# A change to a kernel

A Trainium2 kernel in raw Bass. Each change is traced through the code before it is run; then its result is given, and at the end why.

## The inputs

From the reference program:

~~~python
D_MODEL = 1024
BATCH = 1
SEQ = 2048
DEPTH = 2
DEC_BATCH = 8
DEC_SEQ = 1
PAST_LEN = 4096
PAGE_SIZE = 128
HEAD_DIM = 64
GROUP_W = D_MODEL // 4
CONV_W = GROUP_W
CONV_K = 3
RWKV_W = GROUP_W
RWKV_HEADS = RWKV_W // HEAD_DIM
LORA_W = 64
LORA_A = 64
RWKV_SHIFT_W = 3 * RWKV_W + LORA_W + LORA_A
MLA_HEADS = GROUP_W // HEAD_DIM
Q_RANK = 256
KV_RANK = 128
NOPE_DIM = 64
ROPE_DIM = 32
V_DIM = HEAD_DIM
MLA_W = MLA_HEADS * V_DIM
N_MEM = 256
MEM_HEADS = 4
MEM_W = MEM_HEADS * HEAD_DIM
D_MIX = CONV_W + RWKV_W + MLA_W + MEM_W
IN_SPLITS = (CONV_W, CONV_W, CONV_W, CONV_W, RWKV_SHIFT_W, RWKV_W, Q_RANK, KV_RANK, ROPE_DIM, MLA_W, MEM_W, MEM_W)
D_IN = 4 * CONV_W + RWKV_SHIFT_W + RWKV_W + Q_RANK + KV_RANK + ROPE_DIM + MLA_W + 2 * MEM_W
RWKV_SPLITS = (RWKV_W, RWKV_W, RWKV_W, LORA_W, LORA_A)
Q_BLOCK = 128
RMS_EPS = 1e-6
LNX_EPS = 64e-5
ROPE_BASE = 10000.0
DECAY_SCALE = 0.6065306597
MLA_SCALE = (NOPE_DIM + ROPE_DIM) ** -0.5
NEG_INF = -1e30
~~~

The reference program's inputs, by name, type and shape:

~~~text
x_prompt: float32 [1, 2048, 1024]
x_sample: float32 [8, 1, 1024]
cache_ckv: float32 [2, 320, 128, 128]
cache_krope: float32 [2, 320, 128, 32]
cache_mem_k: float32 [2, 8, 256, 4, 64]
cache_mem_v: float32 [2, 8, 256, 4, 64]
state_conv: float32 [2, 8, 2, 256]
state_rwkv_shift: float32 [2, 8, 896]
state_rwkv: float32 [2, 8, 4, 64, 64]
page_table: int32 [8, 32]
mem_prompt: float32 [1, 256, 1024]
pre_norm_g: float32 [2, 1024]
post_norm_g: float32 [2, 1024]
w_in: float32 [2, 1024, 3360]
w_out: float32 [2, 1024, 1024]
conv_w: float32 [2, 3, 256]
rwkv_mu: float32 [2, 896]
rwkv_w0: float32 [2, 256]
rwkv_w2: float32 [2, 64, 256]
rwkv_a0: float32 [2, 256]
rwkv_a2: float32 [2, 64, 256]
rwkv_k_k: float32 [2, 256]
rwkv_k_a: float32 [2, 256]
rwkv_r_k: float32 [2, 4, 64]
rwkv_lnx_g: float32 [2, 256]
rwkv_lnx_b: float32 [2, 256]
mla_q_norm_g: float32 [2, 256]
mla_w_uq: float32 [2, 256, 384]
mla_kv_norm_g: float32 [2, 128]
mla_w_uk: float32 [2, 128, 4, 64]
mla_w_uv: float32 [2, 128, 4, 64]
mem_norm_g: float32 [2, 1024]
w_mem_k: float32 [2, 1024, 256]
w_mem_v: float32 [2, 1024, 256]
~~~

## The kernel

This version passes the check below. Parts that the changes do not touch are left out, as marked.

~~~python
from contextlib import ExitStack
import concourse.bass as bass
import numpy as np
from concourse import mybir
F32 = mybir.dt.float32
BF16 = mybir.dt.bfloat16
I32 = mybir.dt.int32
ALU = mybir.AluOpType
ACT = mybir.ActivationFunctionType
AX = mybir.AxisListType.X
MULT, ADD, SUB, POW, MAX, MIN = ALU.mult, ALU.add, ALU.subtract, ALU.pow, ALU.max, ALU.min
P = 128
D = 1024
KD = D // P
L = 2
S = 2048
NS = 8
T = 256
NB = S // T
IT = NB + 1
C = 64
HD = 64
NH = 4
PAST, PAGE, NPHYS = 4096, 128, 320
NPG = PAST // PAGE
R, RD, NOPE = 128, 32, 64
NM = 256
# ... lines 28 to 47 left out
VECS = [("conv", 6), ("mu", 7), ("w0", 2), ("a0", 2), ("kk", 2), ("ka", 2), ("rk", 2),
        ("lg", 2), ("lb", 2), ("qn", 2), ("kn", 1), ("mn", 8)]
VOFF, _o = {}, 0
for _n, _c in VECS:
    VOFF[_n] = _o
    _o += _c
NVEC = _o
# ... lines 55 to 97 left out
    def __init__(self, l, block, m=None, e=None):
        self.m, self.e = m, e
        self.l, self.block, self.prompt = l, block, block is not None
        self.px = l * IT + block + 1 if self.prompt else l * IT
# ... lines 102 to 110 left out
        self.last = self.prompt and block + 1 == NB
        self.bank = 0 if self.last else 4
        self.fast = bool(block)
        self.fp = l * (NB - 1) + block - 1 if self.fast else None
class Sig:
    def __init__(self, ctx, nc, name, n, base=0):
        self.h, self.n, self.base = ctx.enter_context(nc.semaphore(name)), n, base
    def at(self, it, k):
        return it * self.n + (k + self.base)
def build_program(nc, a):
    ctx = ExitStack()
    with ctx:
# ... lines 123 to 125 left out
        def sig(name, n, base=0):
            s = Sig(ctx, nc, name, n, base)
            if base:
                begun.append(s)
            return s
# ... lines 131 to 134 left out
        hT = sb("hT", [P, KD, T + NS])
        sproj = sb("sproj", [P, NTILES, NS])
        mix = sb("mix", [P, 8, T])
        pr = sb("pr", [P, 7, T + 1])
# ... lines 139 to 145 left out
        kv = sb("kv", [P, 8192 + 4096])
        memKT = sb("memKT", [P, 2, NM])
        memV = sb("memV", [P, 2, 256])
        wuq = sb("wuq", [P, 2, NH, P])
        wukn = sb("wukn", [P, 256])
        wukT = sb("wukT", [64, NH, R])
        wuv = sb("wuv", [P, 256])
        w2a2 = sb("w2a2", [P, 256])
        vecrow = sb("vecrow", [NVEC, P])
        vec = sb("vec", [P, NVEC])
        postg = sb("postg", [P, D])
        cs = sb("cs", [NOPE + RD, 2, T])
        xin = sb("xin", [P, 2, D])
        st = sb("st", [P, 48]); xsum = sb("xsum", [P, 16])
# ... lines 160 to 175 left out
        shs = sb("shs", [P, 7, NS]); cvs = sb("cvs", [P, 2, NS, 2]); raw = sb("raw", [P, 7, NS])
# ... lines 177 to 179 left out
        smix = sb("smix", [P, 8, NS]); sck = sb("sck", [P, NS]); smq = sb("smq", [P, 2, NS])
# ... lines 181 to 185 left out
        PP = [ctx.enter_context(nc.psum_tensor(f"bank{i}", [P, 512], F32)) for i in range(8)]
# ... lines 187 to 191 left out
        xn = swaa[:, :, :].rearrange("p a t -> p (a t)")
# ... lines 193 to 216 left out
        junk = mix[:, :, :].rearrange("p k t -> p (k t)")
        Q96f = Q96[:, :, :].rearrange("p h t -> p (h t)")
        fst = Q96f[:, 0:5 * P]
        shn = Q96f[0:NS, 0:896]
        cvn = qr[0:2 * NS, 0, :]
        memx = hT[:, :, :].rearrange("p k t -> p (k t)")[:, 0:2 * D].rearrange("p (j d) -> p j d", j=2)
        xfirst = kv[:, 4096:6144].rearrange("p (j d) -> p j d", j=2)
        memT = kv[:, 8192:10240].rearrange("p (k n) -> p k n", k=KD)
# ... lines 225 to 242 left out
        woutd = [wout[:, 0, :], wout[:, 1, :]] + [winf[:, i * D:(i + 1) * D] for i in range(4)] \
# ... lines 244 to 248 left out
        def small(o, k, rows=slice(0, P)):
# ... lines 250 to 257 left out
        ssab = kv[:, 7680 + 424:7680 + 440]
        cko, krs = kv[0:NS, 5632:5760], kv[0:NS, 5760:5792]
        T1f, T2f, T3f = (t[:, :, :].rearrange("p a t -> p (a t)") for t in (T1, T2, T3))
        def K(name, n=None, m=P):
            w = dict(CONSTS)[name] if n is None else n
            return cst[0:m, COFF[name]:COFF[name] + w]
        def V(name, i=0, n=1):
            return vec[:, VOFF[name] + i:VOFF[name] + i + n]
        def mx(B):
            return mix if B.prompt else smix
        ident, bones, ones = K("ident"), K("bones"), K("ones")
# ... lines 269 to 272 left out
        s_const = sig("const_loaded", 0)
        s_lvl = sig("layer_vectors_loaded", 16 * (len(VECS) + 1))
        s_lw = sig("layer_weights_loaded", 16 * 9)
        s_mtl = sig("memory_tokens_loaded", 16)
        s_mw = sig("memory_weights_loaded", 32)
        s_vt = sig("vectors_transposed", 1)
# ... lines 279 to 285 stand in the diff
        s_fp = sig("prompt_states_turned", 1)
        s_fpr = sig("prompt_states_read", 1)
        s_x = sig("x_loaded", 64)
        s_xf = sig("first_rows", 16)
# ... lines 290 to 293 left out
        s_xn = sig("x_normalised", 2, base=1)
        s_xt = sig("x_transposed", 2)
        s_hT = sig("h_ready", 2)
# ... lines 297 to 380 left out
        s_od = sig("residual_stored", 16, base=1)
# ... lines 382 to 417 left out
        def prompt_rows(l, tok):
            rows = xres[l, tok:tok + T, :] if l else a["x_prompt"][0, tok:tok + T, :]
            return rows.rearrange("(t p) d -> p t d", p=P)
# ... lines 421 to 426 stand in the diff
                    body(Block(l, m * 2 + e, m, e), m, e)
        def sample_values(p):
            return PP[6][:, 2 * P + p * NS:2 * P + (p + 1) * NS]
# ... lines 430 to 445 left out
        @blk.sync
        def _(sp):
            for s in begun:
# ... lines 449 to 476 stand in the diff
                sp.dma_start(wm[:, :, 256:512], a["w_mem_v"][sl].rearrange("a (k p) n -> p (a k) n", p=P)).then_inc(s_mw.h, 16)
                if l:
                    sp.wait_ge(s_od.h, s_od.at((l - 1) * IT + 1, 0))
                sp.dma_start(xfirst, prompt_rows(l, 0)).then_inc(s_xf.h, 16)
            for l in range(L):
                sl = bass.ds(l, 1)
                count = [0]
                def put(dst, src):
                    sp.dma_start(dst, src).then_inc(s_lw.h, 16)
# ... lines 486 to 492 stand in the diff
                        sp.sem_inc(s_x.h, 64)
                    rows = xres[l, tok:tok + T, :] if l else a["x_prompt"][0, tok:tok + T, :]
                    for g in range(4):
# ... lines 496 to 506 stand in the diff
                    sp.dma_start(gain[32 * g:32 * g + 32, :], a["pre_norm_g"][sl, 256 * g:256 * g + 256].broadcast_to([32, 256])).then_inc(s_scs.h, 16)
                put(postg[:, :], a["post_norm_g"][sl, :].broadcast_to([P, D]))
                for t in range(2):
                    put(wuq[:, t, :, 0:96], a["mla_w_uq"][sl, t * P:(t + 1) * P, :].rearrange("a p (h n) -> (a p) h n", n=96))
                put(wukn[:, :], a["mla_w_uk"][sl].rearrange("a r h d -> (a r) (h d)"))
# ... lines 512 to 515 left out
                put(shn[:, :], a["state_rwkv_shift"][sl].rearrange("a b c -> (a b) c"))
                put(cvn[:, :], a["state_conv"][sl].rearrange("a b k c -> (a b k) c"))
                assert count[0] == s_lw.n
                def block(B):
                    rope_rows(B)
                    for g in range(2 if B.block else 0, NG):
# ... lines 522 to 529 left out
                        if g == 6 and B.turns:
                            sp.wait_ge(s_od.h, s_od.at(B.ot, 0))
# ... lines 532 to 543 left out
                def repack(i):
                    c = GROUPS[TILES[PAIRS[i]][0]][1]
                    rows = a["w_in"][l, :, c:c + P].rearrange("(p k) n -> p k n", k=KD)
                    sp.dma_start(wfast[l, i, :, 0:2 * 512].rearrange("p (k n) -> p k n", n=P), rows).then_inc(s_wst[0].h, 16)
                    rows = a["w_in"][l, :, c + P:c + 2 * P].rearrange("(p k) n -> p k n", k=KD)[:, KD // 2:KD, :]
                    sp.dma_start(wfast[l, i, :, 3 * 512:4 * 512].rearrange("p (k n) -> p k n", n=P), rows).then_inc(s_wst[1].h, 16)
                def rope_rows(B):
                    tok, n = B.tok, B.n
                    sp.wait_ge(s_kvd.h, s_kvd.at(B.it, 0))
                    for p in (0, NOPE):
                        sp.dma_start(cs[p:p + RD, :, 0:n], csd[:, :, bass.ds(tok, n)].rearrange("c p t -> p c t")).then_inc(s_cs.h, 16)
                def store_rows(ot, tok):
                    sp.wait_ge(s_of.h, s_of.at(ot, 1))
                    o = xres[l + 1:l + 2, bass.ds(tok, T), :].rearrange("a (t p) d -> p (a t) d", p=P)
                    sp.dma_start(o, xin[:, :, :]).then_inc(s_od.h, 16)
# ... lines 559 to 563 left out
                def in_weights(ip, g):
# ... lines 565 to 574 left out
                    src = a["w_in"][sl, :, c0:c0 + w].rearrange("a (p k) n -> p (a k) n", k=KD)
                    for k0, k1 in ([(0, KD)] if c0 else [(1, KD), (0, 1)]):
                        sp.dma_start(win2[g % 2][:, k0:k1, 0:w], src[:, k0:k1, :]).then_inc(s_wi[g % 2].h, 16)
# ... lines 578 to 593 left out
                def out_weights(it, ip, i):
# ... lines 595 to 606 left out
                    sp.dma_start(woutd[i] if last else woutq[i % 4], a["w_out"][sl, k * P:(k + 1) * P, :].rearrange("a p n -> (a p) n")).then_inc(s_wo[i % 4].h, 16)
                def prompt_block(B, m, e):
# ... lines 609 to 620 left out
                    if B.turns:
                        sp.wait_ge(s_xn.h, s_xn.at(B.px + 1, 2))
                    else:
                        sp.wait_ge(s_od.h, s_od.at(B.ot, 0))
# ... lines 625 to 628 left out
                    if B.block == 0:
                        sp.wait_ge(s_mem["kvr"].h, s_mem["kvr"].at(l, 1))
# ... lines 631 to 663 left out
                sp.wait_ge(s_od.h, s_od.at(B.ot, 0))
                sp.dma_start(xin[0:NS, 0, :], sample_rows(l)).then_inc(s_xl.h, 16)
            sp.wait_ge(s_od.h, L * IT * s_od.n + 1)
# ... lines 667 to 670 left out
            sp.wait_ge(s_mem["out"].h, L * s_mem["out"].n + 1)
        @blk.tensor
        def _(pe):
            def mm(out, lhsT, rhs, start=True, stop=True):
                return pe.matmul(out, lhsT, rhs, start=start, stop=stop, skip_group_check=True)
            def tr(out, in_, w):
                return pe.transpose(out, in_, ident[0:w, 0:w])
            def turn_vectors(l):
                pe.wait_ge(s_lvl.h, s_lvl.at(l, s_lvl.n))
                mm(PP[7][:, 0:NVEC], vecrow[:, :], ident[0:NVEC, 0:NVEC]).then_inc(s_vt.h, 1)
            def turn_memory(l):
                for j in range(2):
                    pe.wait_ge(s_mem["xn"].h, s_mem["xn"].at(l, j + 1))
                    for dt in range(KD):
# ... lines 685 to 696 stand in the diff
            def tile(B, t, k0=0, k1=KD):
# ... lines 698 to 703 stand in the diff
                        pe.wait_ge(s_kc.h, s_kc.at(B.ip, 1))
                    if B.fast and t in (7, 8):
                        pe.wait_ge(s_pp.h, s_pp.at(B.fp, 2))
                    elif B.fast and t in (17, 18):
# ... lines 708 to 720 left out
                if f == 64:
                    for k in range(KD):
# ... lines 723 to 837 left out
            def key_norms(B):
                pe.wait_ge(s_sq.h, s_sq.at(B.it, 1))
                mm(halves(6, B.n), bones, T2[:, :, 0:B.n]).then_inc(s_sqd.h, 1)
# ... lines 841 to 844 left out
            def bonus(B):
                pe.wait_ge(s_sq.h, s_sq.at(B.it, 3))
                mm(halves(3, B.n), bones, T2[:, :, 0:B.n]).then_inc(s_sqd.h, 1)
# ... lines 848 to 981 left out
            def attention(B, l, m, e):
# ... lines 983 to 1019 left out
                if B.turns:
                    pe.wait_ge(s_ss.h, s_ss.at(B.px + 1, 1))
                    mm(PP[4][:, 0:8], K("rep"), xsum[:, 0:8]).then_inc(s_xt.h, 2)
# ... lines 1023 to 1080 left out
            def group_norm(B, part):
                if part == 0:
# ... lines 1083 to 1086 left out
                    mm(halves(2, B.n), bones, yy[:, :, 0:B.n]).then_inc(s_lm.h, 1)
                else:
                    pe.wait_ge(s_lc.h, s_lc.at(B.it, 1))
                    mm(halves(2, B.n), bones, T2[:, :, 0:B.n]).then_inc(s_lv.h, 1)
            def project_out(B):
# ... lines 1092 to 1096 left out
                for i0, k in enumerate(OUT_ORDER):
                    if k == 6:
                        pe.wait_ge(s_mix.h, s_mix.at(B.ot, 1))
                    if B.prompt:
                        pe.wait_ge(s_wo[i0 % 4].h, s_wo[i0 % 4].at(B.ip, 16 * (i0 // 4 + 1)))
                    if B.prompt:
                        sample_step(B, i0)
                    wo = woutq[i0 % 4] if B.prompt and not B.last else woutd[i0]
                    if k == 2 and B.prompt:
                        pe.wait_ge(s_lvr.h, s_lvr.at(B.it, 1))
                    for j in range(B.tiles):
                        for i in range(2):
                            last = mm(PP[B.bank + 2 * j + i][0:w, :], mx(B)[:, k, j * P:j * P + w], wo[:, i * 512:(i + 1) * 512],
                                      i0 == 0, i0 == KD - 1)
                    last.then_inc(s_wou.h, 1)
                    if B.last and i0 < 7:
                        decode(B.unit + 1, i0 + 1)
            def project_sample(B, i0, halves):
                k = OUT_ORDER[i0]
# ... lines 1116 to 1122 stand in the diff
            def prompt_states(l):
                tr(PP[6][0:7, 0:P], halo[:, :], P)
                for p in range(2):
                    tr(PP[6][0:2, P + p * P:P + (p + 1) * P], u[:, p, 0:2], P)
                    last = tr(PP[7][0:HD, p * P:(p + 1) * P], BD[:, p, :], P)
                last.then_inc(s_fp.h, 1)
            def sample_step(B, i0):
                l = B.l
                if B.block == 0:
                    if i0 == 1:
# ... lines 1133 to 1136 left out
                    elif i0 == 3:
                        pe.wait_ge(s_sdv.h, s_sdv.at(l, SDV["normed"]))
                        for h in range(NH):
                            for t in range(2):
                                mm(PP[1][:, h * NS:(h + 1) * NS], wuq[:, t, h, :], sqd[:, t, :], t == 0, t == 1)
                        tr(PP[1][0:NS, P:2 * P], sck[:, :], P)
                        tr(PP[1][0:NS, 2 * P:2 * P + RD], skrr, RD).then_inc(s_spe.h, 1)
# ... lines 1144 to 1187 left out
            def decode(n, slot):
# ... lines 1189 to 1202 left out
                def rotary(half):
                    if half == 0:
                        if b < NS - 1:
                            pe.wait_ge(s_of.h, s_of.at(n // NS * IT + b + 1, 0))
# ... lines 1207 to 1257 left out
                elif slot == 7:
                    pe.wait_ge(s_dsr.h, s_dsr.at(n, 1))
                    for half in range(2):
                        last = tr(PP[6][:, half * P:(half + 1) * P], dS[:, half * P:(half + 1) * P], P)
                    last.then_inc(s_dst.h, 1)
                elif slot == 8:
                    pe.wait_ge(s_dm1.h, s_dm1.at(n, 1))
                    tr(PP[7][0:8, 384:512], sd[:, 0:8], P).then_inc(s_dmt.h, 1)
# ... lines 1266 to 1272 left out
                    mm(PP[7][:, 0:NH], dav4[:, :], K("sel")).then_inc(s_dvt.h, 1)
            pe.wait_ge(s_const.h, 32)
            for l in range(L):
                if l == 0:
# ... lines 1277 to 1307 stand in the diff
                    rwkv_chunks(B)
                    attention(B, l, m, e)
                    attention_out(B)
# ... lines 1311 to 1333 left out
        def _(v):
            def drain():
                v.drain()
            def scalars(ap, n):
                return ap.unsqueeze(2).broadcast_to([ap.shape[0], ap.shape[1], n])
# ... lines 1339 to 1341 left out
            def read_vectors(l):
                v.wait_ge(s_vt.h, s_vt.at(l, 1))
                v.tensor_copy(vec[:, :], PP[7][:, 0:NVEC]).then_inc(s_vr.h, 1)
                drain()
            def normalise_memory(l):
                for j in range(2):
                    v.wait_ge(s_mem["ss"].h, s_mem["ss"].at(l, j + 1))
                    last = v.tensor_scalar(st[:, 4 + j:5 + j], st[:, j:j + 1], 1.0 / D, EPS, MULT, ADD)
                    inverse_roots(s_mem["pw"], s_mem["pr"], last, l, j + 1)
                    v.tensor_scalar(memx[:, j, :], memx[:, j, :], st[:, 4 + j:5 + j], None, MULT).then_inc(s_mem["xn"].h, 1)
            def halves(bank, n, parts=P):
                return PP[bank][0:parts, :].rearrange("p (a t) -> p a t", a=2)[:, :, 0:n]
# ... lines 1354 to 1361 stand in the diff
                if k == 0:
                    v.wait_ge(s_scs.h, s_scs.at(B.l, 112))
                    v.wait_ge(s_xr.h, s_xr.at(B.px + 1, 2))
                v.scalar_tensor_tensor(xq[:, k, :], xq[:, k, :], xsum[:, 8 + k:9 + k], gain[:, :], MULT, MULT)
            def turn_rows(B, k0, k1):
                if k0 == 0:
                    v.wait_ge(s_pj.h, s_pj.at(B.ip, NTILES))
                for k in range(k0, k1):
                    last = v.transpose(hT[:, :, 32 * k:32 * k + 32], xq[:, k, :].rearrange("p (i k) -> p k i", k=KD))
                if k1 == 8:
                    last.then_inc(s_hT.h, 2)
                    drain()
                    v.tensor_copy(st[:, 47:48], st[:, 46:47]).then_inc(s_xn.h, 2)
            def token_sums(B):
                h = [[hT[:, a * 4:(a + 1) * 4, j * P:(j + 1) * P] for j in range(2)] for a in range(2)]
# ... lines 1377 to 1397 left out
            def shift(B, a0, a1, seen):
# ... lines 1399 to 1408 left out
                v.tensor_tensor(d, d, scalars(V("mu", a0, a1 - a0), n), MULT)
                drain()
                v.tensor_tensor(cur, cur, d, ADD)
                v.tensor_copy(pr[:, a0:a1, 0:1], halo[:, a0:a1].unsqueeze(2)).then_inc(s_shift.h, 1)
                drain()
            def bonus(B):
                n = B.n
                v.wait_ge(s_sqd.h, s_sqd.at(B.it, 3))
                v.tensor_tensor(bon[:, :, 0:n], halves(3, n), pr[:, 4:6, 1:1 + n], MULT).then_inc(s_bor.h, 1)
            def rwkv_prepare(B):
# ... lines 1419 to 1425 left out
                v.tensor_tensor(t1, kx, scalars(V("kk", 0, 2), n), MULT)
# ... lines 1427 to 1467 left out
                    v.tensor_scalar(T2[:, p, 0:n], aa[:, p, 0:n], -1.0, V("ka", p), ADD, MULT)
# ... lines 1469 to 1473 left out
                v.tensor_tensor(t2, t2, scalars(V("rk", 0, 2), n), MULT).then_inc(s_sq.h, 1)
# ... lines 1475 to 1491 left out
                v.scalar_tensor_tensor(ckr[:, 0:n], ckr[:, 0:n], V("kn"), sqn[:, 0, 0:n], MULT, MULT)
                for t in range(2):
                    last = v.scalar_tensor_tensor(qd[:, t, 0:n], qd[:, t, 0:n], V("qn", t), sqn[:, 1, 0:n], MULT, MULT)
# ... lines 1495 to 1498 left out
                    v.tensor_scalar(T3[:, p, 0:n], taps[p][0], V("conv", p), None, MULT)
                    drain()
                    v.scalar_tensor_tensor(T3[:, p, 0:n], taps[p][1], V("conv", 2 + p), T3[:, p, 0:n], MULT, ADD)
                    drain()
                    v.scalar_tensor_tensor(T3[:, p, 0:n], u[:, p, 2:2 + n], V("conv", 4 + p), T3[:, p, 0:n], MULT, ADD)
# ... lines 1504 to 1623 left out
            def variance(B):
                n = B.n
                v.wait_ge(s_lv.h, s_lv.at(B.it, 1))
                v.tensor_scalar(T1[:, :, 0:n], halves(2, n), 1.0 / HD, LN_EPS, MULT, ADD).then_inc(s_rw.h, 1)
# ... lines 1628 to 1634 left out
                    v.tensor_scalar(yy[:, p, 0:n], yy[:, p, 0:n], V("lg", p), V("lb", p), MULT, ADD)
# ... lines 1636 to 1639 left out
            def attention(B, l, m, e):
                n0, n = steps_before(l, m, e), 8 * (m + 1)
                def masked_max(c):
                    row, kc, _, _, _ = chunk_of(c, m)
                    w, bank = chunk_width(B, c, m), PP[score_bank(c)]
# ... lines 1645 to 1673 left out
            def gate_attention(B):
                n = B.n
                v.wait_ge(s_uv.h, s_uv.at(B.ot, 1))
                if B.prompt:
# ... lines 1678 to 1680 left out
                    v.tensor_tensor(x, x, halves(5, n), MULT).then_inc(s_uvr.h, 1)
                    return
                for p in range(2):
                    v.scalar_tensor_tensor(smix[:, 4 + p, 0:n], smix[:, 4 + p, 0:n], 0.5, sample_values(p), MULT, MULT)
            def memory_max(B, j):
                top, neg, _, _ = mst[j]
                v.wait_ge(s_ms.h, s_ms.at(B.ip, j + 1))
                for h in range(2):
                    v.tensor_reduce(top[:, 2 * h:2 * h + 2], halves(6 * j + h, T), AX, MAX)
# ... lines 1690 to 1695 left out
                drain()
                v.tensor_tensor(Pm[j], Pm[j], scalars(inv, T), MULT).then_inc(s_mn.h, 1)
            def memory_out(B):
                v.wait_ge(s_mo.h, s_mo.at(B.ip, 1))
# ... lines 1700 to 1705 stand in the diff
                    r = st[0:w, 32 + j:33 + j]
                    v.tensor_tensor(r, st[0:w, 8 + 2 * j:9 + 2 * j], st[0:w, 9 + 2 * j:10 + 2 * j], ADD)
                    drain()
                    last = v.tensor_scalar(r, r, 1.0 / D, EPS, MULT, ADD)
                    k = 2 // B.tiles
# ... lines 1711 to 1717 stand in the diff
                    last = v.tensor_tensor(xin[0:w, j, :], xin[0:w, j, :], xn[0:w, :], ADD)
                    if j == B.tiles - 1:
                        last.then_inc(s_of.h, 1)
                    drain()
            def sample_latents(B, scaled):
# ... lines 1723 to 1736 left out
                v.scalar_tensor_tensor(sck[:, :], sproj[:, 7, :], V("kn"), sinv[:, 0, :], MULT, MULT)
                for t in range(2):
                    last = v.scalar_tensor_tensor(sqd[:, t, :], sproj[:, 9 + t, :], V("qn", t), sinv[:, 1, :], MULT, MULT)
# ... lines 1740 to 1755 left out
                src = PP[1][:, 0:32].rearrange("p (h b) -> p b h", h=NH)
# ... lines 1757 to 1760 left out
            def sample_prepare(B, scaled):
# ... lines 1762 to 1768 left out
                v.tensor_tensor(sT3, sT3, scalars(V("mu", 0, 7), NS), MULT)
# ... lines 1770 to 1773 left out
                v.tensor_tensor(sT1, kx, scalars(V("kk", 0, 2), NS), MULT)
# ... lines 1775 to 1778 left out
                    v.tensor_scalar(sT3[:, p, :], cvs[:, p, :, 0], V("conv", p), None, MULT)
                    drain()
                    v.scalar_tensor_tensor(sT3[:, p, :], cvs[:, p, :, 1], V("conv", 2 + p), sT3[:, p, :], MULT, ADD)
                    drain()
                    v.scalar_tensor_tensor(sT3[:, p, :], su[:, p, :], V("conv", 4 + p), sT3[:, p, :], MULT, ADD)
# ... lines 1784 to 1804 left out
                    v.tensor_scalar(sT3[:, p, :], saa[:, p, :], -1.0, V("ka", p), ADD, MULT)
# ... lines 1806 to 1810 left out
                v.tensor_tensor(sT2, sT2, scalars(V("rk", 0, 2), NS), MULT).then_inc(s_sdv.h, 1)
# ... lines 1812 to 1826 left out
            def sample_states(B, steps, turned):
# ... lines 1828 to 1831 left out
                for i in steps:
# ... lines 1833 to 1836 left out
                    for q in range(2):
                        rows = PP[q][:, :].rearrange("p (a j) -> p a j", j=64)
# ... lines 1839 to 1875 left out
                    v.tensor_scalar(syy[:, p, :], syy[:, p, :], V("lg", p), V("lb", p), MULT, ADD)
# ... lines 1877 to 1904 left out
            def decode_shift(n):
# ... lines 1906 to 1909 left out
                v.tensor_scalar(dmx[:, 0:8], ident[0:8, 0:8], dmx[:, 8:9], None, MULT).then_inc(s_dmd.h, 1)
# ... lines 1911 to 1929 left out
            def sample_memory(l):
                v.reciprocal(msum[:, :, :, :].rearrange("p b a h -> p (b a h)"), msum[:, :, :, :].rearrange("p b a h -> p (b a h)"))
                drain()
                for h in range(2):
# ... lines 1934 to 1937 left out
                    mm_ = smix[H, 6:8, 0:NS].rearrange("p a b -> p b a")
                    last = v.scalar_tensor_tensor(mm_, mm_, 0.5, t4, MULT, MULT)
                drain()
                v.tensor_copy(st[:, 47:48], st[:, 46:47]).then_inc(s_mix.h, 1)
            v.memset(st[:, 40:48], 0.0)
# ... lines 1943 to 1948 left out
            v.wait_ge(s_const.h, 32)
            for l in range(L):
                if l == 0:
                    read_vectors(0)
                v.memset(pr[:, :, 0:1], 0.0)
                v.memset(u[:, :, 0:2], 0.0)
                v.memset(BD[:, :, :], 0.0)
                drain()
# ... lines 1957 to 1975 stand in the diff
                def block(B, m, e):
                    rwkv_prepare(B)
                    rwkv_chunks(B)
# ... lines 1979 to 2012 left out
                    if B.block < 5:
                        drain()
                        v.tensor_copy(st[:, 47:48], st[:, 46:47]).then_inc(s_sbk.h, 1)
# ... lines 2016 to 2021 left out
                v.tensor_copy(st[:, 47:48], st[:, 46:47]).then_inc(s_otr.h, 1)
# ... lines 2023 to 2027 left out
                    normalise_memory(l + 1)
                    take_memory(l + 1)
                residual(B)
# ... lines 2031 to 2036 stand in the diff
                def memory_squares(l):
                    act.wait_ge(s_mtl.h, s_mtl.at(l, 16))
                    for j in range(2):
                        act.activation(junk[:, j * D:(j + 1) * D], memx[:, j, :], ACT.Square, accum_out=st[:, j:j + 1]).then_inc(s_mem["ss"].h, 1)
# ... lines 2041 to 2043 left out
                def memory_out():
                    act.wait_ge(s_mem["kvr"].h, s_mem["kvr"].at(l, 1))
                    for j in range(2):
                        act.dma_start(a["mem_k"][sl, j * P:(j + 1) * P, :].rearrange("a m c -> (a m) c"), T1[:, j, :]).then_inc(s_mem["out"].h, 16)
                        act.dma_start(a["mem_v"][sl, j * P:(j + 1) * P, :].rearrange("a m c -> (a m) c"), memV[:, j, :]).then_inc(s_mem["out"].h, 16)
                def rows_of(px):
                    return xfirst if px == l * IT + 1 else xin
                def sum_squares(px, tiles=2, out=flat3(OO)):
                    if px == l * IT + 1:
# ... lines 2053 to 2055 left out
                    for j in range(tiles):
                        if j:
                            act.drain()
                        act.activation(out[:, 0:D], rows_of(px)[:, j, :], ACT.Square, accum_out=st[:, j:j + 1]).then_inc(s_ss.h, 2 // tiles)
                    act.drain()
                def sum_quarters(px):
                    act.wait_ge(s_x.h, s_x.at(px, 64))
                    for t in range(8):
                        if t == 4:
                            act.drain()
                        last = act.activation(flat3(OO)[:, (t % 4) * 256:(t % 4 + 1) * 256], xq[:, t, :], ACT.Square, accum_out=xsum[:, t:t + 1])
                    last.then_inc(s_ss.h, 1)
                def take_sums(px):
# ... lines 2069 to 2078 stand in the diff
                    for dt in range(KD):
                        last = act.mul(hT[:, dt, cols], PP[bank + dt // 4][:, (dt % 4) * P:(dt % 4) * P + w], preT[:, dt:dt + 1])
                    last.then_inc(s_hT.h, k)
                def tile_cols(j):
                    return slice(j * P, (j + 1) * P)
                def take_tile(B, t, o):
                    f = TILES[t][3]
                    bank = tile_bank(t)
                    act.wait_ge(s_pj.h, s_pj.at(B.ip, t + 1))
                    if f == 64:
                        if B.ns:
                            act.activation(sproj[0:f, t, :], PP[bank][f:P, P:P + NS], ACT.Copy)
                        for j in range(2):
                            J = slice(j * P, (j + 1) * P)
                            act.activation(krp[:, J], PP[bank][f * j + RD:f * j + 2 * RD, 0:P], ACT.Copy)
                            last = act.activation(o[:, J], PP[bank][f * j:f * j + RD, 0:P], ACT.Copy)
# ... lines 2095 to 2099 left out
                    act.activation(o, PP[bank][0:o.shape[0], 0:T], ACT.Copy).then_inc(s_pa.h, tiles)
# ... lines 2101 to 2105 left out
                def begin(B):
# ... lines 2107 to 2127 left out
                    def halves(bank, m, parts=P):
                        return PP[bank][0:parts, :].rearrange("p (a t) -> p a t", a=2)[:, :, 0:m]
                    def tanh():
                        act.wait_ge(s_shift.h, s_shift.at(it, 1))
                        act.activation(pr[0:64, 6, 1:1 + n], pr[0:64, 6, 1:1 + n], ACT.Tanh).then_inc(s_lor.h, 1)
# ... lines 2133 to 2160 left out
                def decode(n, t):
# ... lines 2162 to 2196 left out
                    elif t == 10:
                        act.wait_ge(s_dv.h, s_dv.at(n, 1))
                        for j in range(4):
                            last = act.activation(dav4[32 * j:32 * j + NH, :], PP[7][32 * j:32 * j + NH, 256:384], ACT.Copy)
# ... lines 2201 to 2210 stand in the diff
                        act.wait_ge(s_of.h, s_of.at(it, 1))
                        act.dma_start(xres[sn, S:S + NS, :].rearrange("a p d -> p (a d)"), xin[0:NS, 0, :]).then_inc(s_od.h, 16)
                def variance_root(B):
                    act.wait_ge(s_rw.h, s_rw.at(B.it, 2))
                    act.activation(T1[:, :, :], T1[:, :, :], ACT.Ln)
                    act.drain()
                    act.activation(T1[:, :, :], T1[:, :, :], ACT.Exp, scale=-0.5).then_inc(s_rd.h, 1)
                def block(B, m, e):
# ... lines 2219 to 2271 left out
                    for out, src in ((a["ckv"], ckvN), (a["krope"], kro[:, :, :])):
                        act.dma_start(out[sl, bass.ds(B.tok, T), :].rearrange("a (t p) c -> p (a t) c", p=P), src).then_inc(s_co.h, 16)
                    level(2)
                    act.wait_ge(s_kr.h, s_kr.at(B.it, 2))
                    act.activation(vals[:, bass.ds(B.block * 2, 2), :], PP[6][:, :].rearrange("p (a t) -> p a t", a=2), ACT.Copy).then_inc(s_krt.h, 1)
# ... lines 2277 to 2361 left out
                def sample_gates():
# ... lines 2363 to 2366 left out
                    for p in range(2):
                        c = slice(p * NS, (p + 1) * NS)
# ... lines 2369 to 2373 left out
                act.wait_ge(s_vr.h, s_vr.at(l, 1))
                act.mul(nvec[:, 0:2], V("w0", 0, 2), 0.5)
                act.mul(nvec[:, 2:4], V("a0", 0, 2), 0.5)
                act.drain()
                px = l * IT
                act.wait_ge(s_mem["tp"].h, s_mem["tp"].at(l, 2))
                act.wait_ge(s_const.h, 48)
                sum_squares(px, 1, junk)
# ... lines 2382 to 2394 stand in the diff
                if l + 1 < L:
                    memory_squares(l + 1)
                finish(Block(l, None))
        @blk.gpsimd
        def _(pool):
# ... lines 2400 to 2402 left out
            pool.wait_ge(s_const.h, 32)
# ... lines 2404 to 2417 left out
            def x_roots(px, tiles=2):
                k = 2 // tiles
                for j in range(tiles):
# ... lines 2421 to 2425 left out
                    pool.tensor_tensor(st[:, 4 + j:5 + j], st[:, 4 + j:5 + j], mhalf[:, :], POW).then_inc(s_xr.h, k)
# ... lines 2427 to 2435 left out
            for l in range(L):
# ... lines 2437 to 2449 left out
                def gather(b, q):
                    dst, cache, g = (pieces[q], "cache_ckv", 16) if q < 4 else (krg, "cache_krope", 4)
                    pool.indirect_dma_start(dst, None, a[cache].rearrange("l n (g k) r -> (l n g) (k r)", g=g),
                                            bass.IndirectOffsetOnAxis(ap=idc[:, q, b:b + 1], axis=0)).then_inc(s_dg[q].h, 16)
# ... lines 2454 to 2524 left out
~~~

## The check

Each version is built for the chip and then run in the instruction-level simulator with its race detector on. The run must end, and the outputs must be finite and agree with the reference within bounds. A version can fail by a data race, a semaphore race, a deadlock, NaN or inf, wrong values, a read of memory that it has not written, or a refusal by the build. The simulator fills memory that was never written with NaN and refuses most reads of bytes that still belong to an earlier tile. The race detector takes semaphore waits and drains, with what follows from them, as order. Queue order serves between TensorE's matmuls and transposes, except in the row-tile case below; on another engine it does not order a compute instruction's write after an earlier compute instruction's read, whatever the distance. It also counts as data races, when nothing orders them, two engines on one PSUM bank and 32-partition quadrant, reads included; two matmuls from different row tiles of one tiling mode into one bank and quadrant; and two Pool instructions in which different Q7 cores both read or both write the same 16 partitions, the cores being counted from each operand's start partition. A wait on an engine's compute instruction covers its earlier compute instructions. Most reads of SBUF or PSUM bytes last written under another tensor's name are refused, padding included.

## Change 1, to the kernel above

~~~diff
--- before.py
+++ after.py
@@ -279,7 +279,7 @@
         s_vr = sig("vectors_ready", 1, base=1)
         s_wr = sig("small_weights_read", 1)
         s_wt = sig("small_weights_transposed", 1)
-        s_mem = {n: sig("mem_" + n, c, int(n == "out")) for n, c in dict(ss=2, xn=2, tp=2, hT=1, kv=2, kvr=1, kt=1, out=64, pw=2, pr=2).items()}
+        s_mem = {n: sig("mem_" + n, c, int(n == "out")) for n, c in dict(ss=2, xn=2, tp=2, hT=4, kv=2, kvr=1, kt=1, out=64, pw=2, pr=2).items()}
         s_state = sig("states_stored", 16 * (2 + NH), base=1)
         s_sts = sig("decode_states_stored", 16 * (NS + 4))
         s_o0 = sig("first_rows_scaled", 1)
@@ -421,6 +421,24 @@
         def sample_rows(l):
             return xres[l, S:S + NS, :] if l else a["x_sample"][:, 0, :]
         blk = ctx.enter_context(nc.Block())
+        def vector_rows(eng, l):
+            sl = bass.ds(l, 1)
+            def rows(name, src):
+                n = dict(VECS)[name]
+                eng.dma_start(vecrow[VOFF[name]:VOFF[name] + n, :], src.rearrange("a (n p) -> (a n) p", p=P)).then_inc(s_lvl.h, 16)
+            eng.dma_start(preT[:, :], a["pre_norm_g"][sl, :].rearrange("a (p k) -> p (a k)", k=KD)).then_inc(s_lvl.h, 16)
+            rows("conv", a["conv_w"][sl].rearrange("a k c -> a (k c)"))
+            rows("mu", a["rwkv_mu"][sl, :])
+            rows("w0", a["rwkv_w0"][sl, :])
+            rows("a0", a["rwkv_a0"][sl, :])
+            rows("kk", a["rwkv_k_k"][sl, :])
+            rows("ka", a["rwkv_k_a"][sl, :])
+            rows("rk", a["rwkv_r_k"][sl].rearrange("a h d -> a (h d)"))
+            rows("lg", a["rwkv_lnx_g"][sl, :])
+            rows("lb", a["rwkv_lnx_b"][sl, :])
+            rows("qn", a["mla_q_norm_g"][sl, :])
+            rows("kn", a["mla_kv_norm_g"][sl, :])
+            rows("mn", a["mem_norm_g"][sl, :])
         def prompt_loop(eng, body, l):
             for m in range(NB // 2):
                 for e in range(2):
@@ -449,28 +467,13 @@
                 sp.sem_inc(s.h, 1)
             sp.dma_start(cst[:, :], a["cst"]).then_inc(s_const.h, 16)
             sp.dma_start(fmask[:, :], a["fm"]).then_inc(s_const.h, 16)
-            sp.wait_ge(s_const.h, 32)
             def memory_loads(l):
                 sl = bass.ds(l, 1)
                 sp.wait_ge(s_pj.h, s_pj.at(l * NB, 0))
                 sp.dma_start(memx, a["mem_prompt"][0].rearrange("(t p) d -> p t d", p=P)).then_inc(s_mtl.h, 16)
-                def rows(name, src):
-                    n = dict(VECS)[name]
-                    sp.dma_start(vecrow[VOFF[name]:VOFF[name] + n, :], src.rearrange("a (n p) -> (a n) p", p=P)).then_inc(s_lvl.h, 16)
-                sp.wait_ge(s_vr.h, s_vr.at(l, 0))
-                sp.dma_start(preT[:, :], a["pre_norm_g"][sl, :].rearrange("a (p k) -> p (a k)", k=KD)).then_inc(s_lvl.h, 16)
-                rows("conv", a["conv_w"][sl].rearrange("a k c -> a (k c)"))
-                rows("mu", a["rwkv_mu"][sl, :])
-                rows("w0", a["rwkv_w0"][sl, :])
-                rows("a0", a["rwkv_a0"][sl, :])
-                rows("kk", a["rwkv_k_k"][sl, :])
-                rows("ka", a["rwkv_k_a"][sl, :])
-                rows("rk", a["rwkv_r_k"][sl].rearrange("a h d -> a (h d)"))
-                rows("lg", a["rwkv_lnx_g"][sl, :])
-                rows("lb", a["rwkv_lnx_b"][sl, :])
-                rows("qn", a["mla_q_norm_g"][sl, :])
-                rows("kn", a["mla_kv_norm_g"][sl, :])
-                rows("mn", a["mem_norm_g"][sl, :])
+                if l:
+                    sp.wait_ge(s_vr.h, s_vr.at(l, 0))
+                    vector_rows(sp, l)
                 wm = kv[:, 0:4096].rearrange("p (k n) -> p k n", k=KD)
                 sp.wait_ge(s_av.h, s_av.at(l, 0))
                 sp.dma_start(wm[:, :, 0:256], a["w_mem_k"][sl].rearrange("a (k p) n -> p (a k) n", p=P)).then_inc(s_mw.h, 16)
@@ -486,7 +489,6 @@
                     count[0] += 16
                 if l == 0:
                     memory_loads(0)
-                sp.wait_ge(s_od.h, s_od.at(l * IT, 0))
                 def load_x(px, tok):
                     sp.wait_ge(s_xn.h, s_xn.at(px, 0))
                     if px == l * IT + 2:
@@ -496,11 +498,13 @@
                         sp.dma_start(xq[32 * g:32 * g + 32, :, :], rows[:, 256 * g:256 * g + 256].rearrange("(t j) c -> j t c", j=32)).then_inc(s_x.h, 16)
                 sp.wait_ge(s_xn.h, s_xn.at(l * IT, 0))
                 if l == 0:
+                    sp.wait_ge(s_const.h, 32)
                     sp.dma_start(xin[NS:P, 0, :], a["x_prompt"][0, 0:P - NS, :]).then_inc(s_const.h, 16)
                     sp.dma_start(xin[0:NS, 0, :], sample_rows(l)).then_inc(s_x.h, 16)
                     sp.sem_inc(s_x.h, 48)
                 else:
                     sp.sem_inc(s_x.h, 64)
+                sp.wait_ge(s_od.h, s_od.at(l * IT, 0))
                 for p in (0, RD, NOPE):
                     sp.dma_start(scs[p:p + RD, :, :], csd[:, :, S:S + NS].rearrange("c p t -> p c t")).then_inc(s_scs.h, 16)
                 for g in range(4):
@@ -685,12 +689,10 @@
                         c = (dt % 2) * T + j * P
                         last = tr(PP[dt // 2][:, c:c + P], memx[:, j, dt * P:(dt + 1) * P], P)
                     last.then_inc(s_mem["tp"].h, 1)
-            def turn_x(px, j, k=1, bank=6):
-                if j and bank == 6:
-                    pe.wait_ge(s_hT.h, s_hT.at(px, j))
+            def turn_x(px, rows, j, k=1, bank=6):
                 pe.wait_ge(s_xn.h, s_xn.at(px, j + k))
                 for dt in range(KD):
-                    last = tr(PP[bank + dt // 4][:, (dt % 4) * P:(dt % 4 + 1) * P], xn.rearrange("p (c k) -> p k c", k=KD)[:, dt, :], P)
+                    last = tr(PP[bank + dt // 4][:, (dt % 4) * P:(dt % 4 + 1) * P], rows.rearrange("p (c k) -> p k c", k=KD)[:, dt, :], P)
                 last.then_inc(s_xt.h, k)
             def halves(bank, n, parts=P):
                 return PP[bank][0:parts, :].rearrange("p (a t) -> p a t", a=2)[:, :, 0:n]
@@ -698,6 +700,8 @@
                 g, i, c, f = TILES[t]
                 bank = tile_bank(t)
                 if k0 == 0:
+                    if not B.block and t == 4:
+                        pe.wait_ge(s_wr.h, s_wr.at(B.l, 1))
                     if i == 0:
                         pe.wait_ge(s_wi[g % 2].h, s_wi[g % 2].at(B.ip, loads_of_slot(g)))
                     if f == 64:
@@ -1116,7 +1120,7 @@
                 if k < 4:
                     pe.wait_ge(s_srr.h, s_srr.at(B.l, 1))
                 for i in halves:
-                    last = mm(PP[B.bank + i][0:B.n, :], smix[:, k, :], woutd[i0][:, i * 512:(i + 1) * 512],
+                    last = mm(PP[B.bank + i][32 * i:32 * i + B.n, :], smix[:, k, :], woutd[i0][:, i * 512:(i + 1) * 512],
                               i0 == 0, i0 == 5)
                 if halves[-1] == 1:
                     last.then_inc(s_wou.h, 1)
@@ -1277,31 +1281,32 @@
                     turn_vectors(0)
                     turn_memory(0)
                 pe.wait_ge(s_mw.h, s_mw.at(l, s_mw.n))
-                pe.wait_ge(s_mem["hT"].h, s_mem["hT"].at(l, 1))
                 wm = kv[:, 0:4096].rearrange("p (k n) -> p k n", k=KD)
                 for j in range(2):
                     for k in range(KD):
-                        last = mm(PP[2 + j][:, :], memT[:, k, j * P:(j + 1) * P], wm[:, k, :], k == 0, k == KD - 1)
+                        if j == 0 and k % 2 == 0:
+                            pe.wait_ge(s_mem["hT"].h, s_mem["hT"].at(l, k // 2 + 1))
+                        if j == 1 and k == KD // 2:
+                            turn_x(l * IT, xn, 0, 2, bank=4)
+                        last = mm(PP[6 + j][:, :], memT[:, k, j * P:(j + 1) * P], wm[:, k, :], k == 0, k == KD - 1)
                     last.then_inc(s_mem["kv"].h, 1)
-                    if j == 0:
-                        turn_x(l * IT, 0, 2)
-                turn_x(l * IT + 1, 0, bank=4)
+                turn_x(l * IT + 1, xfirst[:, 0, :], 0, bank=0)
+                turn_x(l * IT + 1, xfirst[:, 1, :], 1, bank=2)
+                pe.wait_ge(s_hT.h, s_hT.at(l * IT, 2))
+                pe.wait_ge(s_lw.h, s_lw.at(l, s_lw.n))
+                mm(PP[4][:, 0:NS], shn[:, 0:P], ident[0:NS, 0:NS])
+                for i in range(1, 7):
+                    tr(PP[4][:, i * NS:(i + 1) * NS], shn[:, i * P:(i + 1) * P], NS)
+                for p in range(2):
+                    tr(PP[4][:, 64 + 16 * p:80 + 16 * p], cvn[:, p * P:(p + 1) * P], 16)
                 pe.wait_ge(s_mem["kvr"].h, s_mem["kvr"].at(l, 1))
                 for p in range(2):
                     for j in range(2):
-                        last = tr(PP[1][:, p * T + j * P:p * T + (j + 1) * P], T1[:, j, p * P:(p + 1) * P], P)
+                        last = tr(PP[5][:, p * T + j * P:p * T + (j + 1) * P], T1[:, j, p * P:(p + 1) * P], P)
                 last.then_inc(s_mem["kt"].h, 1)
-                pe.wait_ge(s_lw.h, s_lw.at(l, s_lw.n))
-                mm(PP[0][:, 0:NS], shn[:, 0:P], ident[0:NS, 0:NS])
-                for i in range(1, 7):
-                    tr(PP[0][:, i * NS:(i + 1) * NS], shn[:, i * P:(i + 1) * P], NS)
-                for p in range(2):
-                    tr(PP[0][:, 64 + 16 * p:80 + 16 * p], cvn[:, p * P:(p + 1) * P], 16)
                 for h in range(NH):
-                    last = tr(PP[2][0:64, h * P:(h + 1) * P], wukn[:, h * 64:(h + 1) * 64], P)
+                    last = tr(PP[6][0:64, h * P:(h + 1) * P], wukn[:, h * 64:(h + 1) * 64], P)
                 last.then_inc(s_wt.h, 1)
-                pe.wait_ge(s_wr.h, s_wr.at(l, 1))
-                turn_x(l * IT + 1, 1)
                 def block(B, m, e):
                     pe.wait_ge(s_hT.h, s_hT.at(B.px, 2))
                     project(B)
@@ -1354,8 +1359,7 @@
             def take_memory(l):
                 v.wait_ge(s_mem["tp"].h, s_mem["tp"].at(l, 2))
                 for i in range(4):
-                    last = v.tensor_tensor(memT[:, 2 * i:2 * i + 2, :], halves(i, T), scalars(V("mn", 2 * i, 2), T), MULT)
-                last.then_inc(s_mem["hT"].h, 1)
+                    v.tensor_tensor(memT[:, 2 * i:2 * i + 2, :], halves(i, T), scalars(V("mn", 2 * i, 2), T), MULT).then_inc(s_mem["hT"].h, 1)
             def seen_tiles(B, k):
                 v.wait_ge(s_pa.h, s_pa.at(B.ip, k))
             def scale_rows(B, k):
@@ -1700,6 +1704,7 @@
                 v.scalar_tensor_tensor(mix[:, 6:8, :], mix[:, 6:8, :], 0.5, halves(2, T), MULT, MULT).then_inc(s_mix.h, 1)
             def residual(B):
                 w, it = min(B.n, P), B.ot
+                r0 = 0 if B.prompt else 32
                 v.wait_ge(s_xl.h, s_xl.at(it, 16))
                 v.wait_ge(s_os.h, s_os.at(it, 1))
                 for j in range(B.tiles):
@@ -1711,7 +1716,7 @@
                     inverse_roots(s_pw, s_pr, last, it, (j + 1) * k, k)
                     for i in range(2):
                         q = slice(i * 512, (i + 1) * 512)
-                        last = v.scalar_tensor_tensor(xn[0:w, q], PP[B.bank + 2 * j + i][0:w, :], r, postg[0:w, q], MULT, MULT)
+                        last = v.scalar_tensor_tensor(xn[0:w, q], PP[B.bank + 2 * j + i][r0 * i:r0 * i + w, :], r, postg[0:w, q], MULT, MULT)
                     if j == 0 and B.prompt:
                         last.then_inc(s_o0.h, 1)
                     drain()
@@ -1957,19 +1962,19 @@
                 if l == 0:
                     normalise_memory(0)
                     take_memory(0)
-                v.wait_ge(s_mem["kv"].h, s_mem["kv"].at(l, 2))
                 for j in range(2):
-                    v.tensor_copy(T1[:, j, :], PP[2 + j][:, 0:256])
-                    last = v.tensor_copy(memV[:, j, :], PP[2 + j][:, 256:512])
+                    v.wait_ge(s_mem["kv"].h, s_mem["kv"].at(l, j + 1))
+                    v.tensor_copy(T1[:, j, :], PP[6 + j][:, 0:256])
+                    last = v.tensor_copy(memV[:, j, :], PP[6 + j][:, 256:512])
                 last.then_inc(s_mem["kvr"].h, 1)
                 v.wait_ge(s_mem["kt"].h, s_mem["kt"].at(l, 1))
-                v.tensor_copy(memKT[:, :, :], PP[1][:, :].rearrange("p (a m) -> p a m", a=2))
+                v.tensor_copy(shs[:, :, :], PP[4][:, 0:56].rearrange("p (a b) -> p a b", a=7))
+                v.tensor_copy(cvs[:, :, :, :], PP[4][:, 64:96].rearrange("p (a b k) -> p a b k", a=2, b=NS))
+                v.tensor_copy(memKT[:, :, :], PP[5][:, :].rearrange("p (a m) -> p a m", a=2))
                 v.wait_ge(s_wt.h, s_wt.at(l, 1))
+                v.tensor_copy(wukT[:, :, :], PP[6][0:64, :].rearrange("p (h r) -> p h r", h=NH))
                 v.tensor_copy(wuq[:, :, :, 96:112], wuq[:, :, :, 80:96])
-                v.tensor_copy(wuq[:, :, :, 112:128], wuq[:, :, :, 64:80])
-                v.tensor_copy(wukT[:, :, :], PP[2][0:64, :].rearrange("p (h r) -> p h r", h=NH))
-                v.tensor_copy(shs[:, :, :], PP[0][:, 0:56].rearrange("p (a b) -> p a b", a=7))
-                v.tensor_copy(cvs[:, :, :, :], PP[0][:, 64:96].rearrange("p (a b k) -> p a b k", a=2, b=NS)).then_inc(s_wr.h, 1)
+                v.tensor_copy(wuq[:, :, :, 112:128], wuq[:, :, :, 64:80]).then_inc(s_wr.h, 1)
                 v.wait_ge(s_mem["out"].h, s_mem["out"].at(l, 64))
                 v.tensor_copy(st[:, 47:48], st[:, 46:47])
                 drain()
@@ -2031,6 +2036,7 @@
         @blk.scalar
         def _(act):
             ctx.enter_context(nc.allow_non_contiguous_dma(reason="rows of small states"))
+            vector_rows(act, 0)
             act.wait_ge(s_const.h, 32)
             for l in range(L):
                 sl, sn = bass.ds(l, 1), bass.ds(l + 1, 1)
@@ -2069,10 +2075,9 @@
                     act.wait_ge(s_xt.h, s_xt.at(px, 2))
                     act.activation(xsum[:, 8:16], PP[4][:, 0:8], ACT.Copy).then_inc(s_ss.h, 1)
                 def normalise(px, j, k=1):
-                    if j:
-                        act.wait_ge(s_xt.h, s_xt.at(px, j))
                     act.wait_ge(s_xr.h, s_xr.at(px, j + k))
-                    act.mul(xn[:, :], rows_of(px)[:, j, :], st[:, 4 + j:5 + j]).then_inc(s_xn.h, k)
+                    rows = rows_of(px)[:, j, :]
+                    act.mul(xn[:, :] if px == l * IT else rows, rows, st[:, 4 + j:5 + j]).then_inc(s_xn.h, k)
                 def take_h(px, j, cols, k=1, bank=6):
                     act.wait_ge(s_xt.h, s_xt.at(px, j + k))
                     w = cols.stop - cols.start
@@ -2201,10 +2206,11 @@
                         last.then_inc(s_dvc.h, 1)
                 def finish(B):
                     it, w = B.ot, min(B.n, P)
+                    r0 = 0 if B.prompt else 32
                     act.wait_ge(s_wou.h, s_wou.at(it, KD))
                     for j in range(B.tiles):
                         for i in range(2):
-                            last = act.activation(junk[0:w, (2 * j + i) * 512:(2 * j + i + 1) * 512], PP[B.bank + 2 * j + i][0:w, :], ACT.Square,
+                            last = act.activation(junk[0:w, (2 * j + i) * 512:(2 * j + i + 1) * 512], PP[B.bank + 2 * j + i][r0 * i:r0 * i + w, :], ACT.Square,
                                                   accum_out=st[0:w, 8 + 2 * j + i:9 + 2 * j + i])
                     last.then_inc(s_os.h, 1)
                     if not B.prompt:
@@ -2382,13 +2388,12 @@
                 normalise(px, 0, 2)
                 act.wait_ge(s_xn.h, s_xn.at(px, 2))
                 sum_squares(px + 1, 2, junk)
-                act.wait_ge(s_xt.h, s_xt.at(px, 2))
                 normalise(px + 1, 0)
-                take_h(px, 0, slice(T, T + NS), 2)
-                take_h(px + 1, 0, tile_cols(0), bank=4)
                 normalise(px + 1, 1)
+                take_h(px, 0, slice(T, T + NS), 2, bank=4)
+                take_h(px + 1, 0, tile_cols(0), bank=0)
+                take_h(px + 1, 1, tile_cols(1), bank=2)
                 memory_out()
-                take_h(px + 1, 1, tile_cols(1))
                 prompt_loop(lambda: act, block, l)
                 for t in (9, 10):
                     decode(l * NS + NS - 1, t)
~~~

### Trace

1. Hunks in order.
   - s_mem["hT"] goes from 1 to 4 counts per layer.
   - vector_rows(eng, l) becomes a shared helper (preT, vecrow, s_lvl). ACT runs it for layer 0, SP for layer 1.
   - SP's s_const wait moves down to the xin load. The s_od wait moves below the s_x increments.
   - turn_x takes `rows`, loses its s_hT wait, and uses banks 4/5, 0/1, 2/3.
   - tile() waits s_wr at t == 4 of block 0.
   - The sample projection's second half goes to partitions 32:40. finish and residual follow.
   - Memory K/V move to PP[6], PP[7]; shn/cvn turns to PP[4]; T1 turns to PP[5]; wukn turns to PP[6].
   - take_memory increments four times.
   - V's copies are reordered, with s_wr on the last.
   - normalise works in place on xfirst. ACT's layer start is reordered.

2. s_lvl: VECS has 12 names, so n = 16*13 = 208. vector_rows issues preT plus 12 rows, which is 208. Layer 0 comes wholly from ACT, and vecrow and preT have no earlier user. PE waits for 208, then s_vt, then V's s_vr, and ACT waits s_vr.at(0,1) before reading V(...) and preT. In layer 1 SP waits s_vr.at(1,0) = 2, reached only by the begun increment plus read_vectors(0). The preceding s_pj.at(8,0) wait remains for preT's readers. The dropped layer-0 wait was for value 1, the begun increment only.

3. s_const: do SP loads before the wait need cst or fmask? memx, wm and xfirst come from DRAM inputs and touch neither. The third increment, to 48, is still behind `sp.wait_ge(s_const.h, 32)`, so no wait for 32 can be met by it.

4. s_od: in layer 1 `sp.sem_inc(s_x.h, 64)` now precedes the wait for 9*16+1 = 145. Could ACT read xin early? finish waited s_of.at(it,1) on ACT itself before layer 1, so V's residual writes are visible. The store only reads xin. s_xn.at(IT,0) still precedes the increment, so earlier s_x waits were consumed. The scs and gain loads remain behind s_od.

5. s_mem["hT"], layer 0: V increments after memT 0:2, 2:4, 4:6, 6:8. PE at j=0 waits 1, 2, 3, 4 at k = 0, 2, 4, 6. Layer 1 waits 5..8. Each matmul k reads only memT[k], so the counts cover it. After the fourth wait V has finished with PP[0..3].

6. PP[6] and PP[7] are written early in layer 1, where the old code held PP[6] back behind s_xn. Who may still read them?
   - On V, after take_memory(1) only residual follows, reading banks 4 and 5. Every earlier V read is covered by the hT wait, read_vectors' PP[7] included, since take_memory, which raises hT, comes afterwards.
   - On ACT, decode(…, 9), decode(…, 10), memory_squares(l+1), finish run in that order. V waits s_mem["ss"] before its normalising, so ACT's PP[7] reads are before hT as well. finish reads only banks 4 and 5.
   - Pool has no PSUM access.
   
   Layer 0: PP[7] vectors are read before take_memory. Covered.

7. turn_x(px, xn, 0, 2, bank=4) sits within PP[7]'s accumulation at k=4. The Trainium skill's PSUM page puts the cleared bits in the written bank only, so PP[7]'s sums stay. In layer 1, banks 4/5 were read by finish and residual. The s_xn.at(px,2) increment is after finish on ACT, and finish waited s_of from residual's last instruction. Does it block? ACT's normalise needs s_x, Pool's roots and s_mem["tp"]; none needs kv. No cycle.

8. xfirst in place: sum_squares reads it and drains, then s_xr is waited, then rows are scaled onto themselves. rows_of(px+1) is xfirst for both j, matching PE's xfirst[:,0] and [:,1]. xn is written once, so the two removed s_xt waits had no other target. s_xn for px=0: at(0,2)=3, at(1,1)=4, at(1,2)=5; increments 2, 1, 1 atop the begun 1. s_xt waits are 2, 3, 4, and s_hT waits are 2 and 4. The residual reloads rows into xin, so scaled xfirst is not reused. A later writer of kv must follow PE's reads; block 0's writers follow s_pj, which PE raises afterwards. Pool's gather targets are left out.

9. Banks 0..3 for px+1: PE waited for V's fourth increment (step 5). take_h reads banks 0/1 and 2/3 and raises s_hT to at(px+1,2), which block 0 awaits before projecting.

10. PP[4] for shn: `pe.wait_ge(s_hT.h, s_hT.at(l * IT, 2))` follows take_h's reads of PP[4] and PP[5]. V reads PP[4], PP[5] after kt, raised by a later PE instruction; the skill's TensorE page says matmuls complete in program order. PP[6] is rewritten by wukn only after kvr, whose instruction follows both j reads. V reads it after s_wt. T1 is complete at kvr. s_lw now precedes kvr on PE; visible puts depend on nothing from kvr, and lines 512-515 are left out.

11. s_wr: the old PE wait came before any block. Now tiles 0..3 of block 0 may be written while V reads PP[4], PP[5], PP[6]. Is that a collision? It depends on tile_bank(0..3), which is left out. The choice of t == 4 fits tiles 0..3 on banks 0..3, but no line proves it. wuq, wukT and memKT are used by PE after tile 4. shs and cvs are read by V, in its own stream after a drain.

12. Sample projection: bank 4, so i=0 writes PP[4][0:8] and i=1 writes PP[5][32:40], K = 128. Start partition 32 is a legal column tile, and both matmuls span all rows, so no different-row-tile pair arises. First matmul i0 == 0 clears quadrant 1 of bank 5. finish and residual read [32*i : 32*i+8]; junk, st, xn and postg stay at 0:8. ACT already reads PSUM at partition 64 or 96 into partition 0. In residual the SBUF operands st and postg both start at 0, and only the PSUM one is at 32, so the vector page's two-SBUF-input hazard does not arise. If project_out served the sample for any k, its [0:w] output would miss row 32. Lines 1092-1096 are left out; project_sample raises s_wou on every k with a second half and has its own start and stop.

13. memory_out now follows all take_h calls and waits kvr, which needs PE only up to the K/V matmuls. V waits out afterwards. No cycle.

14. No printed line yields a fault. The riskiest new access is tiles 0..3 of block 0 beside V's reads of PP[4..6], bounded by the t == 4 wait. Next is the early PP[6] write, closed by hT after ss. Residual risk lies in tile_bank, the sample path of project_out and the gather buffers. The forecast is a pass.

Verdict before the run: it passes the check (chance of passing: 77 in 100).

### Result

The version passed the check. It also gave the right result on a Trainium2 chip.

## Why change 1 passed

A near version failed with a data race:

~~~text
PsumBankConflict: PSUM bank conflict (core 0): PE WRITE(bank2) and the earlier DVE READ(bank2) both use PSUM bank 2, partitions 0-31, and nothing orders them: the earlier instruction is DVE instruction #17 and engine PE is only synchronized with DVE instructions through #15.
Prior Instruction I-22891 : DVE TensorTensor out=[dt.float32@kv_set+9216:[[12288, 128], [1, 512]]] in=[dt.float32@bank2_set:[[512, 128], [1, 512]], dt.float32@vec_set+34:[[38, 128], [1, 2], [0, 256]]] op=AluOpType.mult  update:S[mem_hT]++1
[cut]
~~~

From that version to this one (the hunks that bear on the fault; 2 others are left out):

~~~diff
--- before.py
+++ after.py
@@ -1288,23 +1288,23 @@
                             pe.wait_ge(s_mem["hT"].h, s_mem["hT"].at(l, k // 2 + 1))
                         if j == 1 and k == KD // 2:
-                            turn_x(l * IT, xn, 0, 2)
-                        last = mm(PP[2 + j][:, :], memT[:, k, j * P:(j + 1) * P], wm[:, k, :], k == 0, k == KD - 1)
+                            turn_x(l * IT, xn, 0, 2, bank=4)
+                        last = mm(PP[6 + j][:, :], memT[:, k, j * P:(j + 1) * P], wm[:, k, :], k == 0, k == KD - 1)
                     last.then_inc(s_mem["kv"].h, 1)
-                turn_x(l * IT + 1, xfirst[:, 0, :], 0, bank=4)
+                turn_x(l * IT + 1, xfirst[:, 0, :], 0, bank=0)
+                turn_x(l * IT + 1, xfirst[:, 1, :], 1, bank=2)
                 pe.wait_ge(s_hT.h, s_hT.at(l * IT, 2))
-                turn_x(l * IT + 1, xfirst[:, 1, :], 1)
                 pe.wait_ge(s_lw.h, s_lw.at(l, s_lw.n))
-                mm(PP[0][:, 0:NS], shn[:, 0:P], ident[0:NS, 0:NS])
+                mm(PP[4][:, 0:NS], shn[:, 0:P], ident[0:NS, 0:NS])
                 for i in range(1, 7):
-                    tr(PP[0][:, i * NS:(i + 1) * NS], shn[:, i * P:(i + 1) * P], NS)
+                    tr(PP[4][:, i * NS:(i + 1) * NS], shn[:, i * P:(i + 1) * P], NS)
                 for p in range(2):
-                    tr(PP[0][:, 64 + 16 * p:80 + 16 * p], cvn[:, p * P:(p + 1) * P], 16)
+                    tr(PP[4][:, 64 + 16 * p:80 + 16 * p], cvn[:, p * P:(p + 1) * P], 16)
                 pe.wait_ge(s_mem["kvr"].h, s_mem["kvr"].at(l, 1))
                 for p in range(2):
                     for j in range(2):
-                        last = tr(PP[1][:, p * T + j * P:p * T + (j + 1) * P], T1[:, j, p * P:(p + 1) * P], P)
+                        last = tr(PP[5][:, p * T + j * P:p * T + (j + 1) * P], T1[:, j, p * P:(p + 1) * P], P)
                 last.then_inc(s_mem["kt"].h, 1)
                 for h in range(NH):
-                    last = tr(PP[2][0:64, h * P:(h + 1) * P], wukn[:, h * 64:(h + 1) * 64], P)
+                    last = tr(PP[6][0:64, h * P:(h + 1) * P], wukn[:, h * 64:(h + 1) * 64], P)
                 last.then_inc(s_wt.h, 1)
                 def block(B, m, e):
@@ -1965,13 +1965,13 @@
                 for j in range(2):
                     v.wait_ge(s_mem["kv"].h, s_mem["kv"].at(l, j + 1))
-                    v.tensor_copy(T1[:, j, :], PP[2 + j][:, 0:256])
-                    last = v.tensor_copy(memV[:, j, :], PP[2 + j][:, 256:512])
+                    v.tensor_copy(T1[:, j, :], PP[6 + j][:, 0:256])
+                    last = v.tensor_copy(memV[:, j, :], PP[6 + j][:, 256:512])
                 last.then_inc(s_mem["kvr"].h, 1)
                 v.wait_ge(s_mem["kt"].h, s_mem["kt"].at(l, 1))
-                v.tensor_copy(shs[:, :, :], PP[0][:, 0:56].rearrange("p (a b) -> p a b", a=7))
-                v.tensor_copy(cvs[:, :, :, :], PP[0][:, 64:96].rearrange("p (a b k) -> p a b k", a=2, b=NS)).then_inc(s_wr.h, 1)
-                v.tensor_copy(memKT[:, :, :], PP[1][:, :].rearrange("p (a m) -> p a m", a=2)).then_inc(s_wr.h, 1)
+                v.tensor_copy(shs[:, :, :], PP[4][:, 0:56].rearrange("p (a b) -> p a b", a=7))
+                v.tensor_copy(cvs[:, :, :, :], PP[4][:, 64:96].rearrange("p (a b k) -> p a b k", a=2, b=NS))
+                v.tensor_copy(memKT[:, :, :], PP[5][:, :].rearrange("p (a m) -> p a m", a=2))
                 v.wait_ge(s_wt.h, s_wt.at(l, 1))
-                v.tensor_copy(wukT[:, :, :], PP[2][0:64, :].rearrange("p (h r) -> p h r", h=NH)).then_inc(s_wr.h, 1)
+                v.tensor_copy(wukT[:, :, :], PP[6][0:64, :].rearrange("p (h r) -> p h r", h=NH))
                 v.tensor_copy(wuq[:, :, :, 96:112], wuq[:, :, :, 80:96])
                 v.tensor_copy(wuq[:, :, :, 112:128], wuq[:, :, :, 64:80]).then_inc(s_wr.h, 1)
@@ -2391,7 +2391,7 @@
                 normalise(px + 1, 0)
                 normalise(px + 1, 1)
-                take_h(px, 0, slice(T, T + NS), 2)
-                take_h(px + 1, 0, tile_cols(0), bank=4)
-                take_h(px + 1, 1, tile_cols(1))
+                take_h(px, 0, slice(T, T + NS), 2, bank=4)
+                take_h(px + 1, 0, tile_cols(0), bank=0)
+                take_h(px + 1, 1, tile_cols(1), bank=2)
                 memory_out()
                 prompt_loop(lambda: act, block, l)
~~~

The easiest place to break is the split of `s_mem["hT"]` into four increments. PE now starts the memory K/V matmuls after the first one, while V's `take_memory` is still reading PP[1], PP[2] and PP[3]. A count k // 2 + 1 covers the memT slices that the matmul reads, but not the banks that `take_memory`'s remaining iterations still read. The line that keeps it right is `last = mm(PP[6 + j][:, :], memT[:, k, ...`: neither output bank is among the four that `halves(i, T)` reads.

The near version wrote `PP[2 + j]`. Its message names the DVE read of bank2 with output kv+9216 = 8192 + 4*256, which is memT[4], and scalar vec+34 = 30 + 4, which is "mn" at 4. That is i = 2, instruction #17. PE was synchronized through #15, which is i = 0, the first count. The PE write is therefore likely the j = 0, k = 0 matmul. In the kernel before the change, PP[2 + j] was safe because the single increment came after i = 3.

The rule, from the message and the PSUM page, is that two engines on one bank and quadrant need an order. The turns of xfirst use banks 0 to 3 only after PE has waited for the fourth count, and V and ACT read the moved banks to match.

The trace in hindsight. Steps 5, 6 and 9 decided it: V leaves PP[0..3] only at the fourth count, PP[6] has no reader left when the first matmul writes it, and banks 0 to 3 are reused afterwards. Recounted: 16*13 = 208, 9*16+1 = 145, `s_mem["hT"]` waits 1 to 4 and 5 to 8, `s_xn` waits 3, 4 and 5. Step 14 put the block-0 tiles first, although the near version failed at the K/V output bank.

Steps 8 (Pool's gathers), 10 (some weight loads), 11 (`tile_bank`, and PE's later uses of wuq, wukT and memKT) and 12 (the sample path of `project_out`) rested on left-out lines. The simulator pass settles these for the checker; for the chip there is only the right result of its own run.

To carry over. When one increment at the end of a loop is split so that a TensorE consumer can start early, check the PSUM bank that the consumer writes against the banks that the remaining iterations still read, not only the data that it reads.
